# A change to a kernel

A Trainium2 kernel in raw Bass. Each change is traced through the code before it is run; then its result is given, and at the end why.

## The inputs

From the reference program:

~~~python
D_MODEL = 1024
BATCH = 1
SEQ = 512
DEPTH = 2
DEC_BATCH = 8
DEC_SEQ = 1
PAST_LEN = 2048
PAGE_SIZE = 128
N_HEADS = 8
N_KV_HEADS = 2
KV_GROUP = N_HEADS // N_KV_HEADS
ATTN_WIDTH = D_MODEL // 2
HEAD_DIM = ATTN_WIDTH // N_HEADS
ROPE_THETA = 500000.0
N_IDX_HEADS = 8
IDX_DIM = 64
TOPK_MAX = 256
Q_BLOCK = 128
POOL_WINDOWS = (2, 4, 8, 16)
N_POOL_GROUPS = len(POOL_WINDOWS)
POOL_WIDTH = D_MODEL - ATTN_WIDTH
POOL_GROUP_DIM = POOL_WIDTH // N_POOL_GROUPS
POOL_BUF = max(POOL_WINDOWS) - 1
D_FF = 2816
CONV_WIDTH = 3
RMS_EPS = 1e-6
SPLIT_SIZES = (ATTN_WIDTH, N_KV_HEADS * HEAD_DIM, N_KV_HEADS * HEAD_DIM,
               N_IDX_HEADS * IDX_DIM, IDX_DIM, N_IDX_HEADS, POOL_WIDTH)
IN_WIDTH = sum(SPLIT_SIZES)
kernel_name = "hymba_dsa_pool_convffn_step"
_drawn_inputs = setup_inputs
def setup_inputs(seed: int = 0) -> dict:
    key = jax.random.key(seed)
    ks = jax.random.split(key, 24)
    n_pages = PAST_LEN // PAGE_SIZE
    n_phys = (DEC_BATCH * n_pages * 5) // 4
    f32 = jnp.float32
    nrm = lambda k, shape, s=1.0: jax.random.normal(k, shape, f32) * s
    gain = lambda k: 1.0 + 0.05 * jax.random.normal(k, (DEPTH, D_MODEL), f32)
    page_table = jax.random.permutation(ks[7], n_phys)[:DEC_BATCH * n_pages].reshape(DEC_BATCH, n_pages).astype(jnp.int32)
    return {
        'x_prompt': nrm(ks[0], (BATCH, SEQ, D_MODEL)),
        'x_sample': nrm(ks[1], (DEC_BATCH, DEC_SEQ, D_MODEL)),
        'cache_k': nrm(ks[2], (DEPTH, n_phys, PAGE_SIZE, N_KV_HEADS, HEAD_DIM)),
        'cache_v': nrm(ks[3], (DEPTH, n_phys, PAGE_SIZE, N_KV_HEADS, HEAD_DIM)),
        'cache_idx_k': nrm(ks[4], (DEPTH, n_phys, PAGE_SIZE, IDX_DIM)),
        'state_pool': nrm(ks[5], (DEPTH, DEC_BATCH, POOL_BUF, POOL_WIDTH)),
        'state_conv': nrm(ks[6], (DEPTH, DEC_BATCH, CONV_WIDTH - 1, D_FF)),
        'page_table': page_table,
        'g_pre_mix': gain(ks[8]),
        'w_in': nrm(ks[9], (DEPTH, D_MODEL, IN_WIDTH), D_MODEL ** -0.5),
        'w_pool': nrm(ks[10], (DEPTH, N_POOL_GROUPS, POOL_GROUP_DIM, POOL_GROUP_DIM), POOL_GROUP_DIM ** -0.5),
        'pool_scale': 1.0 + 0.1 * nrm(ks[11], (DEPTH, POOL_WIDTH)),
        'w_out': nrm(ks[12], (DEPTH, D_MODEL, D_MODEL), D_MODEL ** -0.5),
        'g_post_mix': gain(ks[13]),
        'g_pre_ffn': gain(ks[14]),
        'w_gate': nrm(ks[15], (DEPTH, D_MODEL, D_FF), D_MODEL ** -0.5),
        'w_val': nrm(ks[16], (DEPTH, D_MODEL, D_FF), D_MODEL ** -0.5),
        'conv_w': nrm(ks[17], (DEPTH, CONV_WIDTH, D_FF), 0.5),
        'conv_b': nrm(ks[18], (DEPTH, D_FF), 0.02),
        'w_down': nrm(ks[19], (DEPTH, D_FF, D_MODEL), D_FF ** -0.5),
        'g_post_ffn': gain(ks[20]),
    }
def setup_inputs(seed=0):
    import zlib
    import numpy as np
    out = dict(_drawn_inputs(seed))
    spreads = {}
    factors = {'conv_b': 2.801}
    for name, (base, spread) in spreads.items():
        noise = np.random.default_rng([zlib.crc32(name.encode()), seed]).standard_normal(out[name].shape)
        drawn = base * np.exp(spread * noise) if base else spread * noise
        out[name] = __import__('jax').numpy.asarray(drawn.astype(out[name].dtype))
    for name, factor in factors.items():
        out[name] = (out[name] * factor).astype(out[name].dtype)
    return out
~~~

## The kernel

This version passes the check below. Parts that the changes do not touch are left out, as marked.

~~~python
from contextlib import ExitStack
import numpy as np
import concourse.bass as bass
from concourse import mybir
F32 = mybir.dt.float32
BF16 = mybir.dt.bfloat16
I32 = mybir.dt.int32
ALU = mybir.AluOpType
ACT = mybir.ActivationFunctionType
AX = mybir.AxisListType
P = 128
D_MODEL, SEQ, DEPTH, NB = 1024, 512, 2, 8
PAST, PAGE = 2048, 128
N_PHYS = 160
N_HEADS, HD = 8, 64
TOPK_P, TOPK_S = 128, 256
WINDOWS = (2, 4, 8, 16)
POOL_BUF = 15
D_FF = 2816
EPS = 1e-6
ROPE_THETA = 500000.0
Q0, K0, V0, QI0, KI0, XP0, IN_WIDTH = 0, 512, 640, 768, 1280, 1352, 1864
KD = D_MODEL // P
NF = D_FF // P
TOK = SEQ + NB
HT = TOK // 2
NT = SEQ // P
NPG = PAST // PAGE
NPP = NPG // 2
KVW = 328
NEG = -3.0e38
TAKEN = -3.3e38
KEYS_BEFORE = {1: 0, 2: 256, 3: 640}
KEYS_ALL = 1152
_CONST = [("ident", P), ("ones", P), ("cosT", TOK), ("sinT", TOK), ("cosN", 40), ("sinN", 40), ("rot", P),
# ... lines 36 to 42 left out
NCONST = _n
def constants():
    c = np.zeros((P, NCONST), np.float32)
    def put(name, a, rows=P):
        lo, hi = CO[name]
        c[:rows, lo:hi] = a
# ... lines 49 to 55 left out
    ct, st, rot = np.ones((P, TOK)), np.zeros((P, TOK)), np.zeros((P, P))
# ... lines 57 to 91 left out
    lo, hi = CO["bits"]
# ... lines 93 to 96 left out
QI_T, XP_T, Q_T, PM_T, WO_T, GV_T = 0, 4, 8, 12, 16, 24
DN_T = GV_T + 2 * NF
TILES = DN_T + KD
EVAC_GATE = 24
EVAC_DN = EVAC_GATE + NF
EVACS = EVAC_DN + KD
C_WO, C_GV = 8, 12
C_DN = C_GV + NF
CHUNKS = C_DN + KD
CHUNK_DMAS = {0: 3, 1: 1, 2: 1, 3: 1, 4: 1, 5: 4, 6: 4, 7: 1, 8: 3, 9: 3, 10: 3, 11: 3}
def dmas_before(c):
    return sum(CHUNK_DMAS.get(i, 2 if i < C_DN else 1) for i in range(c % 2, c + 1, 2))
SLOT_DMAS = (dmas_before(CHUNKS - 2), dmas_before(CHUNKS - 1))
UNITS = NT * N_HEADS
BITS = 31
def build(nc, A, O, scratch):
    ctx = ExitStack()
    class Signal:
        def __init__(self, name, per):
            self.sem, self.per = ctx.enter_context(nc.semaphore(name)), per
        def __call__(self, rnd, n):
            return self.sem, rnd * self.per + n
    class Steps(Signal):
        def begin(self, rnd):
            self.rnd, self.n = rnd, 0
        def add(self, ins):
            ins.then_inc(self.sem, 1)
            self.n += 1
        def last(self):
            return self(self.rnd, self.n)
        def end(self):
            assert self.n == self.per, (self.sem, self.n)
    with ctx:
        def sb(name, shape, dt=F32):
            return ctx.enter_context(nc.sbuf_tensor(name, shape, dt))
        C = sb("C", [P, NCONST])
        def const(name, rows=P):
            lo, hi = CO[name]
            return C[0:rows, lo:hi]
# ... lines 136 to 142 left out
        W = sb("W", [P, 2, NF * P])
        vec_rows = sb("vec_rows", [P, P])
        V = sb("V", [P, P])
# ... lines 146 to 148 left out
        NAT = sb("NAT", [P, 5, KVW])
# ... lines 150 to 152 left out
        WI = sb("WI", [P, 5, 8])
        QQ = sb("QQ", [P, 8 * TOK])
        qiT = QQ[:, 0:4 * TOK].rearrange("p (k t) -> p k t", k=4)
        qT = QQ[:, 4 * TOK:].rearrange("p (k t) -> p k t", k=4)
        conv_rows = QQ[0:16, 0:D_FF]
        QZ = sb("QZ", [P, 2, TOK])
        SQ = sb("SQ", [P, 4, TOK])
        RB = SQ[:, :, 0:SEQ]
        SQ0 = SQ[:, 0, :]
        ix = SQ0[0:16, 0:256].rearrange("p (w b i) -> p w b i", w=2, b=NB)
        ixf = SQ0[0:16, 256:384].rearrange("p (b i) -> p b i", b=NB)
        ixi = SQ0[0:16, 384:512].bitcast(I32).rearrange("p (b i) -> p b i", b=NB)
        sc2 = SQ[:, 1, 0:P]
        pT2 = SQ[:, 1, P:2 * P].rearrange("p (t c) -> p t c", t=2)
        QC = sb("QC", [P, 2, TOK])
        TS = sb("TS", [P, TOK])
        rstd = sb("rstd", [P, TOK])
        SEL = sb("SEL", [P, 3 * KEYS_ALL])
        SCT, WK, NOT = (SEL[:, i * KEYS_ALL:(i + 1) * KEYS_ALL] for i in range(3))
        M8 = sb("M8", [P, 8])
        XPb = sb("XPb", [P, 4, POOL_BUF + SEQ])
        XS = sb("XS", [P, 4, NB])
        G = SEL[:, 0:2 * 522].rearrange("p (a t) -> p a t", a=2)
        CV = SEL[:, 1044:1044 + 2 * TOK].rearrange("p (a t) -> p a t", a=2)
        GE = SEL[:, 2084:2084 + 2 * TOK].rearrange("p (a t) -> p a t", a=2)
        CVO = QQ[32:42, 0:D_FF]
        POUT, POUT2 = QZ[0:15, 0, 0:512], QZ[0:NB, 1, 0:512]
        S, S2, J, J2, SA, PA = (yR[0:64, 6144 + 257 * i:6401 + 257 * i] for i in range(6))
        posI = yR[:, 7686:8070].bitcast(I32).rearrange("p (a c) -> p a c", a=3)
        IK = yR[:, 0:64 * P].rearrange("p (j d) -> p j d", j=64)
        KG = yR[:, 0:16 * P].rearrange("p (j d) -> p j d", j=16)
        VG = yR[:, 2048:4096].rearrange("p (j d) -> p j d", j=16)
        KTS = yR[:, 4096:6144].rearrange("p (j d) -> p j d", j=16)
        DIFF = yR[:, 8192:8192 + 4 * TOK].rearrange("p (g t) -> p g t", g=4)
        OA = yR[:, 8192:9216].bitcast(BF16).rearrange("p (c i) -> p c i", i=16)
        OB = yR[:, 9216:11264].bitcast(BF16).rearrange("p (c w i) -> p c w i", w=2, i=16)
        LA = moR[:, 0:4 * 527].rearrange("p (g t) -> p g t", g=4)
        LB = moR[:, 2108:2108 + 3 * 527].rearrange("p (g t) -> p g t", g=3)
        KIS = moR[:, 0:1024].rearrange("p (a t) -> p a t", a=2)
        SW = moR[:, 1024:2048]
        ARS = moR[:, 0:1024].rearrange("p (a t) -> p a t", a=2)
        ARP = moR[:, 1024:3072].rearrange("p (a t) -> p a t", a=4)
        ART = moR[:, 3072:4096].rearrange("p (a t) -> p a t", a=2)
        att = sb("att", [P, 4, 4])
        PT = sb("PT", [P, NB, NPG], I32)
# ... lines 198 to 210 left out
        IDX = sb("IDX", [P, NB, 2], I32)
# ... lines 212 to 215 left out
        ps = ctx.enter_context(nc.psum_tensor("ps", [P, 8, 512], F32))
        def main(g):
            return ps[:, 2 * (g % 2):2 * (g % 2) + 2, 0:HT]
        def halves(ap):
            return ap.rearrange("p (f t) -> p f t", f=2)
# ... lines 221 to 242 left out
        evac = Signal("evac", EVACS)
# ... lines 244 to 251 left out
        sel_ready = Signal("sel_ready", 3)
# ... lines 253 to 260 left out
        sT_mm = Signal("sT_mm", 2)
        sT_ev = Signal("sT_ev", 1)
# ... lines 263 to 311 left out
        passed = {e.engine: Signal(f"passed{i}", 0) for i, e in
                  enumerate((nc.sync, nc.gpsimd, nc.tensor, nc.scalar, nc.vector))}
        ffn_step = Steps("ffn_step", 4)
        pool_step = Signal("pool_step", 1)
        def gain(a, k):
            return V[:, 8 * a + k:8 * a + k + 1]
        G_PRE_MIX, G_POST_MIX, G_PRE_FFN, G_POST_FFN = range(4)
        def wslot(c):
            return W[:, c % 2, :]
        def pair_w(c):
            return wslot(c)[:, 0:2048].rearrange("p (k n) -> p k n", k=KD)
        x_rows = yR[:, 0:NT * D_MODEL].rearrange("p (t d) -> p t d", t=NT)
        xs_rows = yR[0:NB, 4096:4096 + D_MODEL]
        def wait_alone(eng, sem, value):
            eng.wait_ge(sem, value)
            eng.sem_inc(passed[eng.engine].sem, 1)
        block = ctx.enter_context(nc.Block())
        @block.sync
        def _(sp):
            sp.dma_start(C[:, :], A["consts"]).then_inc(const_in.sem, 16)
            sp.dma_start(PT[:, :, :].rearrange("p b j -> p (b j)"),
                         A["page_table"].rearrange("b j -> (b j)").partition_broadcast(P)).then_inc(const_in.sem, 16)
            sp.dma_start(x_rows, A["x_prompt"][0].rearrange("(t p) d -> p t d", p=P)).then_inc(x_in.sem, 16)
            sp.dma_start(xs_rows, A["x_sample"][:, 0, :]).then_inc(x_in.sem, 16)
            def layer(l):
                w_in = A["w_in"][l].rearrange("(k p) n -> p k n", p=P)
                def load(c):
                    s = w_in_slot[c % 2].sem
                    if c == 0:
                        d = wslot(0)[:, 0:KD * KVW].rearrange("p (k n) -> p k n", k=KD)
                        sp.dma_start(d[:, :, 0:128], w_in[:, :, K0:K0 + 128]).then_inc(s, 16)
                        sp.dma_start(d[:, :, 128:200], w_in[:, :, KI0:KI0 + 72]).then_inc(s, 16)
                        sp.dma_start(d[:, :, 200:328], w_in[:, :, V0:V0 + 128]).then_inc(s, 16)
# ... lines 345 to 418 left out
                def gate_value(i, slot):
                    d = W[:, slot, 0:2048].rearrange("p (a k n) -> p a k n", a=2, k=KD)
                    for a, name in enumerate(("w_gate", "w_val")):
                        sp.dma_start(d[:, a], A[name][l].rearrange("(k p) (i n) -> p k i n", p=P, n=P)[:, :, i, :]
                                     ).then_inc(w_in_slot[slot].sem, 16)
# ... lines 424 to 450 left out
        def _(gp):
# ... lines 452 to 456 left out
            def cos_part(l, j):
                wait_alone(gp, *evac(l, (QI_T if j < 4 else Q_T - 4) + j + 1))
                if j >= 2:
                    wait_alone(gp, *rope_done(l, j - 1))
                nc.gpsimd.tensor_tensor(QC[:, j % 2, :], QZ[:, j % 2, :], const("cosT"), ALU.mult
                                        ).then_inc(qc_ready.sem, 1)
            def add_updates(l, at):
                for k in range(KD):
                    wait_alone(gp, *upd(l, at + k + 1))
                    nc.gpsimd.tensor_tensor(xT[:, k, :], xT[:, k, :], mo[:, k, :], ALU.add
                                            ).then_inc(x_ready.sem, 1)
            def layer(l):
# ... lines 469 to 476 left out
                for j in range(4):
                    cos_part(l, j)
                wait_alone(gp, *evac(l, Q_T))
                wait_alone(gp, *stok_ready(l, 2))
                wait_alone(gp, *sdot_mm(l, 17))
# ... lines 482 to 514 left out
        def _(pe):
# ... lines 516 to 526 left out
            def squares(l, n, k):
                for f in range(2):
                    last = mm(ps[:, 4 + f, 0:HT], ones, SQ[:, k % 4, f * HT:(f + 1) * HT],
                              start=(k == 0), stop=(k == KD - 1))
                last.then_inc(sq_used.sem, 1)
            def arrived(l, c):
                pe.wait_ge(*w_in_slot[c % 2](l, 16 * dmas_before(c)))
            def product(g, lhsT, rhs, nk, extras=None, before=None):
                for k in range(nk):
                    if before:
                        before(k)
                    for f in range(2):
                        last = mm(ps[:, 2 * (g % 2) + f, 0:HT], lhsT(k), rhs[:, k, f * HT:(f + 1) * HT],
                                  start=(k == 0), stop=(k == nk - 1))
                    if extras and k % 2 == 1 and k < nk - 1:
                        extras.pop(0)()
                last.then_inc(tile_done.sem, 1)
                if extras:
                    extras.pop(0)()
            def layer(l):
# ... lines 547 to 561 left out
                for t in range(5):
                    m, bank = (P, t) if t < NT else (NB, 6)
                    pe.wait_ge(*(evac(l, 0) if t < NT else prep_ev(l, 3)))
                    for k in range(KD):
                        if t == 0:
# ... lines 567 to 569 left out
                    last.then_inc(kv_mm.sem, 1)
                def tile8(g, c, u, rhs=hT, **kw):
                    product(g, lambda k: pair_w(c)[:, k, u * P:(u + 1) * P], rhs, KD, **kw)
                def partner(j):
                    pe.wait_ge(*evac(l, (QI_T if j < 4 else Q_T - 4) + j + 1))
                    if j == 0:
                        pe.wait_ge(*kv_ev(l, 5))
                        pe.wait_ge(*kt_ev(l, 4))
                    elif j == 4:
                        pe.wait_ge(*sw_used(l, 8))
                    else:
                        pe.wait_ge(*rot_used(l, j))
                    for f in range(2):
                        last = mm(ps[:, 6 + f, 0:HT], const("rot"), QZ[:, j % 2, f * HT:(f + 1) * HT],
                                  start=True, stop=True)
                    last.then_inc(rot_mm.sem, 1)
                for j in range(4):
                    if j % 2 == 0:
                        arrived(l, 1 + j // 2)
                    pe.wait_ge(*(kv_ev(l, 2 + 2 * j) if j < 2 else evac(l, j - 1)))
                    tile8(QI_T + j, 1 + j // 2, j % 2)
                    if j == 1:
# ... lines 592 to 606 left out
                for d in range(24):
# ... lines 608 to 614 left out
                    mm(ps[:, 4 + d % 2, 0:P * (t + 1)], qiT[rows, h // 2, t * P:(t + 1) * P],
                       kiT[rows, 0:P * (t + 1)], start=True, stop=True).then_inc(dot_mm.sem, 1)
                pe.wait_ge(*rot_used(l, 4))
                mm(ps[:, 6, 0:32], const("swap"), qiT[:, 0:4, SEQ:TOK], start=True, stop=True
                   ).then_inc(qib_mm.sem, 1)
                pe.wait_ge(*wd_ready(l, 1))
                mm(ps[:, 7, 0:64], ones[0:8, :], wdiag[:, :, :].rearrange("p b h -> p (b h)"),
                   start=True, stop=True).then_inc(qib_mm.sem, 1)
                def page_products(g):
                    pe.wait_ge(*pg_ev(l, g + 1))
                    for i in range(4):
                        q = 4 * g + i
                        last = mm(ps[:, 6 + q // 32, 16 * (q % 32):16 * (q % 32) + 16],
                                  KIS[:, g % 2, i * P:(i + 1) * P], qib[:, q // NPP, :], start=True, stop=True)
                    last.then_inc(sdot_mm.sem, 1)
                pe.wait_ge(*pages_in(l, 16 * 64))
                for g in range(16):
                    pe.wait_ge(*(dot_relu(l, 23 + g) if g < 2 else pg_ev(l, g - 1)))
                    for i in range(4):
                        last = turn(ps[:, 4 + g % 2, i * P:(i + 1) * P], IK[:, 4 * g + i, :], ident)
                    last.then_inc(pg_mm.sem, 1)
                    if g == 1:
                        pe.wait_ge(*qib_ev(l, 5))
                    if g >= 1:
                        page_products(g - 1)
                page_products(15)
                mm(ps[0:NB, 4, 0:64], kiT[0:64, SEQ:TOK], qib[0:64, :, 0:8], start=True, stop=True
                   ).then_inc(sdot_mm.sem, 1)
                for j in range(4):
                    if j % 2 == 0:
                        arrived(l, 3 + j // 2)
                    pe.wait_ge(*evac(l, XP_T + j - 1))
                    tile8(XP_T + j, 3 + j // 2, j % 2)
                def scores_turned():
                    wait_alone(pe, *stok_ready(l, 2))
                    for e in range(2):
                        last = turn(ps[0:64, 4, e * P:(e + 1) * P], sTok[:, e:P:2], ident)
                    last.then_inc(sT_mm.sem, 1)
                    mm(ps[0:64, 5, 0:1], const("newrow", 8), snew[:, :], start=True, stop=True
                       ).then_inc(sT_mm.sem, 1)
                def count(s):
                    def go():
                        wait_alone(pe, *cnt_ready(l, s + 1))
                        mm(ps[0:64, 4 + s % 2, 300:301], const("same", 64), (cntB if s % 2 else cntA),
                           start=True, stop=True).then_inc(cnt_mm.sem, 1)
                    return go
                extras = [scores_turned] + [count(s) for s in range(1 + BITS)]
                for j in range(4):
                    if j % 2 == 0:
                        arrived(l, 5 + j // 2)
                    pe.wait_ge(*evac(l, Q_T + j - 1))
                    tile8(Q_T + j, 5 + j // 2, j % 2, extras=extras)
                    if j >= 1:
                        partner(3 + j)
                partner(7)
                pe.wait_ge(*rot_used(l, 8))
                for g in range(4):
                    turn(ps[0:15, 6, g * P:(g + 1) * P], XPb[:, g, 512:527], ident)
                for g in range(4):
                    last = turn(ps[0:NB, 7, g * P:(g + 1) * P], XS[:, g, :], ident)
                last.then_inc(pout_mm.sem, 1)
                arrived(l, 7)
                wp = wslot(7)[:, 0:512].rearrange("p (g d) -> p g d", g=4)
                for g in range(4):
                    pe.wait_ge(*evac(l, PM_T + g - 1))
                    pe.wait_ge(*diff_ready(l, 2 * g + 2))
                    for f in range(2):
                        last = mm(ps[:, 2 * (g % 2) + f, 0:HT], wp[:, g, :], DIFF[:, g, f * HT:(f + 1) * HT],
                                  start=True, stop=True)
                    last.then_inc(tile_done.sem, 1)
                    for _ in range(3):
                        if extras:
                            extras.pop(0)()
                while extras:
                    extras.pop(0)()
                def pick_a():
                    wait_alone(pe, *pick_ready(l, 2))
                    wait_alone(pe, *evac(l, WO_T))
                    mm(ps[0:64, 3, 0:1], const("same", 64), cntA, start=True, stop=True).then_inc(pick_mm.sem, 1)
                    mm(ps[0:64, 3, 1:2], const("below", 64), cntB, start=True, stop=True).then_inc(pick_mm.sem, 1)
                def pick_b():
                    wait_alone(pe, *pick_ready(l, 3))
                    mm(ps[0:64, 3, 2:3], const("below", 64), cntA, start=True, stop=True).then_inc(pick_mm.sem, 1)
                    mm(ps[0:64, 3, 3:4], const("newto", 64), J[:, 256:257], start=True, stop=True
                       ).then_inc(pick_mm.sem, 1)
                def pick_c():
                    wait_alone(pe, *pick_ready(l, 4))
                    for g in range(2):
                        last = turn(ps[:, 3, P + 64 * g:P + 64 * g + 64], S2[:, g * P:(g + 1) * P],
                                    ident[0:64, 0:64])
                    last.then_inc(pos_mm.sem, 1)
                def pick_d():
                    wait_alone(pe, *hot_ready(l, 1))
                    for b in range(NB):
                        for g in range(2):
                            for pp in range(NPP):
                                c = 64 * g + NPP * b + pp
                                last = mm(ps[0:16, 3, 256 + 32 * b:288 + 32 * b], OA[:, c, :],
                                          OB[:, c, :, :].rearrange("p w i -> p (w i)"),
                                          start=(g == 0 and pp == 0), stop=(g == 1 and pp == NPP - 1))
                    last.then_inc(list_mm.sem, 1)
                picks = {1: pick_a, 3: pick_b, 5: pick_c, 9: pick_d}
                def scores(i):
                    t, h = divmod(i, N_HEADS)
                    rows = slice(64 * (h // 4), 64 * (h // 4) + 64)
                    if i == 0:
                        pe.wait_ge(*rope_done(l, 8))
                        pe.wait_ge(*evac(l, WO_T))
                    if i >= 3:
                        pe.wait_ge(*qk_used(l, i - 2))
                    mm(ps[:, i % 3, 0:P * (t + 1)], qT[rows, h % 4, t * P:(t + 1) * P],
                       kT[rows, 0:P * (t + 1)], start=True, stop=True).then_inc(qk_mm.sem, 1)
                def turn_probs(i):
                    t = i // N_HEADS
                    pe.wait_ge(*prob_ready(l, i + 1))
                    if i >= 2:
                        pe.wait_ge(*pt_ev(l, i - 1))
                    for kt in range(t + 1):
                        last = turn(ps[:, 4 + i % 2, kt * P:(kt + 1) * P], ARP[:, i % 4, kt * P:(kt + 1) * P], ident)
                    last.then_inc(pt_mm.sem, 1)
# ... lines 735 to 773 left out
                mm(ps[0:64, 3, 400:408], qb[:, :, :].rearrange("p b h -> p (b h)"), kT[:, SEQ:TOK],
                   start=True, stop=True).then_inc(qs_mm.sem, 1)
                wait_alone(pe, *sp_ready(l, 2))
                for t in range(2):
# ... lines 778 to 792 left out
                for m in range(KD):
                    if m % 2 == 0:
                        arrived(l, C_WO + m // 2)
                    if m >= 2:
                        pe.wait_ge(*evac(l, WO_T + m - 1))
                        squares(l, 1, m - 2)
                    tile8(WO_T + m, C_WO + m // 2, m % 2)
                for k in (6, 7):
                    pe.wait_ge(*evac(l, WO_T + k + 1))
                    squares(l, 1, k)
                for k in range(KD):
                    pe.wait_ge(*sq_ready(l, KD + k + 1))
                    squares(l, 2, k)
                def gate_value(i, r, u, first):
# ... lines 807 to 809 left out
                    def h_there(k):
                        pe.wait_ge(*h_ready(l, KD + k + 1))
                    pe.wait_ge(*evac(l, i + EVAC_GATE))
                    product(0, lambda k: w[:, 0, k, :], hT, KD, before=h_there if first and u == 0 else None)
                    if first and u == 0:
                        pe.wait_ge(*evac(l, GV_T))
                    else:
                        pe.wait_ge(*val_used(l, i))
                    product(1, lambda k: w[:, 1, k, :], hT, KD)
                    pe.wait_ge(*evac(l, i + EVAC_GATE + 1))
                    if not first:
                        pe.wait_ge(*co_ev(l, i - 1))
# ... lines 822 to 827 left out
                for m in range(KD):
                    arrived(l, C_DN + m)
                    if m < 2:
                        pe.wait_ge(*val_used(l, NF))
                        pe.wait_ge(*evac(l, EVAC_DN))
                    else:
                        pe.wait_ge(*evac(l, EVAC_DN + m - 1))
                        squares(l, 3, m - 2)
                    c = C_DN + m
                    product(DN_T + m, lambda k: wslot(c)[:, k * P:(k + 1) * P], yT, NF)
                for k in (6, 7):
                    pe.wait_ge(*evac(l, EVAC_DN + k + 1))
                    squares(l, 3, k)
            with pe.Fori(0, DEPTH) as l:
# ... lines 842 to 853 left out
        def _(act):
            def copy(out, in_):
                return nc.scalar.activation(out, in_, ACT.Copy)
# ... lines 857 to 861 left out
            def roots(l, n):
                for f in range(2):
                    act.wait_ge(*var_ready(l, 2 * n + f + 1))
                    r = rstd[:, f * HT:(f + 1) * HT]
                    nc.scalar.activation(r, r, ACT.Sqrt).then_inc(root_ready.sem, 1)
            def squares_of_x(l, n):
                for k in range(KD):
                    act.wait_ge(*x_ready(l, 4 * n + k + 1))
                    if k >= 4:
                        act.wait_ge(*sq_used(l, KD * n + k - 3))
                    nc.scalar.activation(SQ[:, k % 4, :], xT[:, k, :], ACT.Square).then_inc(sq_ready.sem, 1)
            def output_tile(l, n, g, k):
                act.wait_ge(*tile_done(l, g + 1))
                if k >= 4:
                    act.wait_ge(*sq_used(l, KD * n + k - 3))
                copy(halves(mo[:, k, :]), main(g))
                nc.scalar.activation(halves(SQ[:, k % 4, :]), main(g), ACT.Square).then_inc(evac.sem, 1)
            def layer(l):
                act.wait_ge(*prep_mm(l, 1))
# ... lines 881 to 891 left out
                def q_copy(j, g):
                    act.wait_ge(*tile_done(l, g + 1))
                    if j >= 2:
                        act.wait_ge(*rot_mm(l, j - 1))
                        act.wait_ge(*qc_ready(l, j - 1))
                    copy(halves(QZ[:, j % 2, :]), main(g)).then_inc(evac.sem, 1)
                q_copy(0, QI_T)
                q_copy(1, QI_T + 1)
# ... lines 900 to 920 left out
                heads = "p b (j two) -> p two j b"
                lo, hi = slice(0, 64), slice(64, 128)
                low = q[lo, :, 0:8].rearrange(heads, two=2)
                high = q[hi, :, 8:16].rearrange(heads, two=2)
                swapped = ps[:, 6, 0:32].rearrange("p (j b) -> p j b", j=4)
                copy(low[:, 0], qiT[lo, :, SEQ:TOK]).then_inc(qib_ev.sem, 1)
                copy(low[:, 1], swapped[lo]).then_inc(qib_ev.sem, 1)
                copy(high[:, 1], qiT[hi, :, SEQ:TOK]).then_inc(qib_ev.sem, 1)
                copy(high[:, 0], swapped[hi]).then_inc(qib_ev.sem, 1)
                act.wait_ge(*qib_mm(l, 2))
                copy(wbc[:, :, :].rearrange("p b h -> p (b h)"), ps[:, 7, 0:64]).then_inc(qib_ev.sem, 1)
                for g in range(16):
                    act.wait_ge(*pg_mm(l, g + 1))
                    if g >= 2:
                        act.wait_ge(*sdot_mm(l, g - 1))
                    copy(KIS[:, g % 2, :], ps[:, 4 + g % 2, :]).then_inc(pg_ev.sem, 1)
                for j in range(4):
                    act.wait_ge(*tile_done(l, XP_T + j + 1))
                    X = ps[:, 2 * (j % 2):2 * (j % 2) + 2, :]
                    copy(XPb[:, j, POOL_BUF:POOL_BUF + HT], X[:, 0, 0:HT])
                    copy(XPb[:, j, POOL_BUF + HT:], X[:, 1, 0:SEQ - HT])
                    copy(XS[:, j, :], X[:, 1, SEQ - HT:HT]).then_inc(evac.sem, 1)
                act.wait_ge(*sT_mm(l, 1))
                copy(S[:, 0:256].rearrange("p (r e) -> p e r", e=2),
                     ps[0:64, 4, 0:256].rearrange("p (e r) -> p e r", e=2)).then_inc(sT_ev.sem, 1)
                for j in range(4):
                    q_copy(4 + j, Q_T + j)
                act.wait_ge(*pout_mm(l, 1))
                act.wait_ge(*qc_ready(l, 8))
                copy(POUT[0:15, :], ps[0:15, 6, :])
                copy(POUT2[:, :], ps[0:NB, 7, :]).then_inc(pout_ev.sem, 1)
                for g in range(4):
                    act.wait_ge(*tile_done(l, PM_T + g + 1))
                    nc.scalar.activation(halves(hT[:, 4 + g, :]), main(g), ACT.Copy, scale=V[:, 32 + g:33 + g]
                                         ).then_inc(evac.sem, 1)
                act.wait_ge(*rope_done(l, 8))
                copy(qb[lo, :, 0:4].rearrange("p b j -> p j b"), qT[lo, :, SEQ:TOK]).then_inc(qib_ev.sem, 1)
                copy(qb[hi, :, 4:8].rearrange("p b j -> p j b"), qT[hi, :, SEQ:TOK]).then_inc(qib_ev.sem, 1)
                def exponentials(i):
                    n = P * (1 + i // N_HEADS)
                    act.wait_ge(*neg_max(l, i + 1))
                    if i >= 4:
                        act.wait_ge(*pt_mm(l, i - 3))
                    a = att[:, i % 4, :]
                    nc.scalar.activation(ARP[:, i % 4, 0:n], ARS[:, i % 2, 0:n], ACT.Exp, bias=a[:, 0:1],
                                         accum_out=a[:, 1:2]).then_inc(exp_done.sem, 1)
                def probs_copied(i):
                    n = P * (1 + i // N_HEADS)
                    act.wait_ge(*pt_mm(l, i + 1))
                    if i >= 2:
                        act.wait_ge(*pv_mm(l, i - 1))
                    copy(ART[:, i % 2, 0:n], ps[:, 4 + i % 2, 0:n]).then_inc(pt_ev.sem, 1)
# ... lines 973 to 1009 left out
                def gate_tile(i, u, first):
                    act.wait_ge(*tile_done(l, i * 2 + GV_T + 1))
                    if not first:
                        act.wait_ge(*conv_done(l, i - 1))
                        act.wait_ge(*co_mm(l, i - 1))
                    copy(halves(G[:, u, 2:522]), main(0)).then_inc(evac.sem, 1)
                    act.wait_ge(*conv_done(l, i + 1))
                    if not first:
# ... lines 1018 to 1040 left out
        def _(dve):
# ... lines 1042 to 1054 left out
            def inverse_root(l, n):
                dve.wait_ge(*sq_used(l, KD * (n + 1)))
                for f in range(2):
                    ts(rstd[:, f * HT:(f + 1) * HT], ps[:, 4 + f, 0:HT], 1.0 / D_MODEL, EPS, ALU.mult, ALU.add
                       ).then_inc(var_ready.sem, 1)
                for f in range(2):
                    r = rstd[:, f * HT:(f + 1) * HT]
                    dve.wait_ge(*root_ready(l, 2 * n + f + 1))
                    nc.vector.reciprocal(r, r).then_inc(rstd_ready.sem, 1)
                dve.wait_ge(*rstd_ready(l, 2 * n + 2))
            def normed(l, n, a):
                inverse_root(l, n)
                for k in range(KD):
                    stt(hT[:, k, :], xT[:, k, :], gain(a, k), rstd[:, :], ALU.mult, ALU.mult).then_inc(h_ready.sem, 1)
            def update(l, n, a):
                inverse_root(l, n)
                for k in range(KD):
                    stt(mo[:, k, :], mo[:, k, :], gain(a, k), rstd[:, :], ALU.mult, ALU.mult).then_inc(upd.sem, 1)
            def layer(l):
                st = dve_step
                st.begin(l)
                def then_wait(ins):
                    st.add(ins)
                    wait_alone(dve, *st.last())
                dve.wait_ge(*prep_ev(l, 3))
                normed(l, 0, G_PRE_MIX)
# ... lines 1081 to 1088 left out
                st.add(tt(r4[2], x2, c, ALU.mult))
                then_wait(tt(r4[3], x1, s, ALU.mult))
                tt(x1, r4[0], r4[1], ALU.subtract)
                tt(x2, r4[2], r4[3], ALU.add).then_inc(nat_ready.sem, 1)
                ts(WI[:, :, :], NAT[:, :, 192:200], 8 ** -0.5, None, ALU.mult).then_inc(nat_ready.sem, 1)
                dve.wait_ge(*nat_ready(l, 2))
                tt(wdiag[:, :, :], WI[0:8, 4, :].unsqueeze(1).broadcast_to([8, NB, 8]),
                   ident[0:8, 0:8].unsqueeze(2).broadcast_to([8, NB, 8]), ALU.mult).then_inc(wd_ready.sem, 1)
                def rope(j):
                    dst = qiT[:, j, :] if j < 4 else qT[:, j - 4, :]
                    dve.wait_ge(*rot_mm(l, j + 1))
                    if j:
                        dve.wait_ge(*rope_done(l, j))
                    tt(halves(TS[:, :]), ps[:, 6:8, 0:HT], halves(const("sinT")), ALU.mult).then_inc(rot_used.sem, 1)
                    dve.wait_ge(*rot_used(l, j + 1))
                    dve.wait_ge(*qc_ready(l, j + 1))
                    tt(dst, TS[:, :], QC[:, j % 2, :], ALU.add).then_inc(rope_done.sem, 1)
                for j in range(4):
                    rope(j)
                for d in range(24):
                    t, h = 1 + d // 8, d % 8
                    n = P * (t + 1)
                    sc = SCT[:, KEYS_BEFORE[t]:KEYS_BEFORE[t] + n]
                    dve.wait_ge(*dot_relu(l, d + 1))
                    if h:
                        dve.wait_ge(*dot_acc(l, d))
                    stt(sc, RB[:, d % 4, 0:n], WI[:, t, h:h + 1],
                        sc if h else const("mask")[:, 384 - P * t:384 - P * t + n],
                        ALU.mult, ALU.add).then_inc(dot_acc.sem, 1)
                wait_alone(dve, *dot_acc(l, 24))
                def choose(t, r):
                    lo, n = KEYS_BEFORE[t], P * (t + 1)
                    left = (SCT if r == 0 else WK)[:, lo:lo + n]
                    then_wait(nc.vector.max(M8[:, :], left))
                    then_wait(nc.vector.match_replace(WK[:, lo:lo + n], M8[:, :], left, TAKEN))
                    if r == TOPK_P // 8 - 1:
                        tt(NOT[:, lo:lo + n], WK[:, lo:lo + n], SCT[:, lo:lo + n], ALU.is_ge
                           ).then_inc(sel_ready.sem, 1)
                for t in (1, 2):
                    for r in range(TOPK_P // 8):
                        choose(t, r)
                dve.wait_ge(*sdot_mm(l, 17))
                dve.wait_ge(*qib_ev(l, 5))
                for b in range(NB):
                    stt(SW[:, P * b:P * b + P].rearrange("p (j h) -> p j h", h=8),
                        ps[:, 6 + b // 4, P * (b % 4):P * (b % 4) + P].rearrange("p (j h) -> p j h", h=8), 0.0,
                        wbc[:, b:b + 1, :].broadcast_to([P, 16, 8]), ALU.max, ALU.mult).then_inc(sw_used.sem, 1)
                stt(sdot[:, :], ps[0:8, 4, 0:64], 0.0, wdiag[:, :, :].rearrange("p b h -> p (b h)"),
                    ALU.max, ALU.mult).then_inc(sw_used.sem, 1)
                dve.wait_ge(*sw_used(l, 9))
                nc.vector.tensor_reduce(sTok[:, :], SW.rearrange("p (c h) -> p c h", h=8), AX.X, ALU.add
                                        ).then_inc(stok_ready.sem, 1)
                nc.vector.tensor_reduce(snew[:, :], sdot[:, :], AX.X, ALU.add).then_inc(stok_ready.sem, 1)
                cand = candI[:, 0:1].bitcast(F32)
                thr = cols[:, 7:8]
                def count(s):
                    src, by = (S, 0.0) if s == 0 else (S2, cand)
                    ts(J[:, :], src[:, :], by, None, ALU.is_ge, ALU.add, accum_out=(cntB if s % 2 else cntA)
                       ).then_inc(cnt_ready.sem, 1)
                def counted(s):
                    return ps[0:64, 4 + s % 2, 300:301]
                def bits_start():
                    dve.wait_ge(*sT_ev(l, 1))
                    dve.wait_ge(*sT_mm(l, 2))
                    then_wait(tt(S[:, 256:257], ps[0:64, 5, 0:1], const("newneg", 64), ALU.add))
                    count(0)
                def bits_sign():
                    dve.wait_ge(*cnt_mm(l, 1))
                    then_wait(ts(cols[:, 8:9], counted(0), float(TOPK_S), -2.0, ALU.is_lt, ALU.mult))
                    st.add(ts(sgn, cols[:, 8:9], 1.0, None, ALU.add))
                    then_wait(ts(kth, cols[:, 8:9], -(PAST + 1 - 2 * TOPK_S + 1) / 2.0, float(TOPK_S),
                                 ALU.mult, ALU.add))
                    st.add(ts(S2[:, 0:256], S[:, 0:256], sgn, None, ALU.mult))
                    st.add(stt(S2[:, 256:257], ps[0:64, 5, 0:1], sgn, const("newneg", 64), ALU.mult, ALU.add))
                    then_wait(nc.vector.tensor_copy(candI[:, 0:1], const("bits", 64).bitcast(I32)[:, 30:31]))
                    count(1)
                def bit(s):
                    b = BITS - s
                    bits = const("bits", 64).bitcast(I32)
                    dve.wait_ge(*cnt_mm(l, s + 1))
                    then_wait(ts(candI[:, 1:2], counted(s), kth, float(1 << b), ALU.is_lt, ALU.mult))
                    if b:
                        then_wait(stt(candI[:, 0:1], candI[:, 1:2], bits[:, b - 1:b], candI[:, 0:1],
                                      ALU.bitwise_or, ALU.bitwise_xor))
                        count(s + 1)
                    else:
                        then_wait(tt(candI[:, 0:1], candI[:, 1:2], candI[:, 0:1], ALU.bitwise_xor))
                        then_wait(tt(thr, cand, sgn, ALU.mult))
                steps = [bits_start, bits_sign] + [lambda s=s: bit(s) for s in range(1, BITS + 1)]
                def pooled(g):
                    w = WINDOWS[g]
                    res = (LA[:, 0], LB[:, 0], LA[:, 2], LB[:, 2])[g]
                    edge = const("edge")[:, POOL_BUF * g:POOL_BUF * (g + 1)]
                    if g == 0:
                        dve.wait_ge(*sums_ready(l, 4))
                        dve.wait_ge(*evac(l, Q_T))
                    then_wait(tt(res[:, 15:30], res[:, 15:30], edge, ALU.mult))
                    stt(DIFF[:, g, 0:SEQ], res[:, 15:527], 1.0 / w, XPb[:, g, 15:527], ALU.mult, ALU.subtract
                        ).then_inc(diff_ready.sem, 1)
                    stt(DIFF[:, g, SEQ:TOK], XS[:, g, :], 1.0 / w - 1.0, prevs[:, 8 * g:8 * g + 8],
                        ALU.mult, ALU.add).then_inc(diff_ready.sem, 1)
                for r in range(TOPK_P // 8):
                    choose(3, r)
                    for _ in range(2):
                        if steps:
                            steps.pop(0)()
                    for j in {4: (4,), 6: (5,), 7: (6, 7)}.get(r, ()):
                        rope(j)
                    if r == 7:
                        for g in range(4):
                            pooled(g)
                while steps:
                    steps.pop(0)()
                def pick_a():
                    ts(J[:, :], S[:, :], thr, None, ALU.is_gt, ALU.add, accum_out=cntA).then_inc(pick_ready.sem, 1)
                    ts(J2[:, :], S[:, :], thr, None, ALU.is_equal, ALU.add, accum_out=cntB
                       ).then_inc(pick_ready.sem, 1)
                def pick_b():
                    dve.wait_ge(*pick_mm(l, 2))
                    dve.wait_ge(*pick_ready(l, 2))
                    st.add(ts(need, ps[0:64, 3, 0:1], -1.0, float(TOPK_S), ALU.mult, ALU.add))
                    then_wait(nc.vector.tensor_copy(offs, ps[0:64, 3, 1:2]))
                    then_wait(nc.vector.tensor_tensor_scan(S2[:, :], J2[:, :], J2[:, :], offs, ALU.add, ALU.bypass))
                    then_wait(stt(S2[:, :], S2[:, :], need, J2[:, :], ALU.is_le, ALU.mult))
                    then_wait(tt(J[:, :], J[:, :], S2[:, :], ALU.add))
                    ts(J2[:, 0:256], J[:, 0:256], 1.0, None, ALU.mult, ALU.add, accum_out=cntA
                       ).then_inc(pick_ready.sem, 1)
                def pick_c():
                    dve.wait_ge(*pick_mm(l, 4))
                    st.add(nc.vector.tensor_copy(snegc, ps[0:64, 3, 3:4]))
                    then_wait(nc.vector.tensor_copy(offs, ps[0:64, 3, 2:3]))
                    then_wait(nc.vector.tensor_tensor_scan(S2[:, 0:256], J[:, 0:256], J[:, 0:256], offs,
                                                           ALU.add, ALU.bypass))
                    tt(S2[:, 0:256], S2[:, 0:256], J[:, 0:256], ALU.mult).then_inc(pick_ready.sem, 1)
                def pick_d():
                    dve.wait_ge(*pos_mm(l, 1))
                    then_wait(ts(posI[:, 0, :], ps[:, 3, P:2 * P], -1.0, None, ALU.add))
                    st.add(ts(posI[:, 1, :], posI[:, 0, :], 4, None, ALU.arith_shift_right))
                    then_wait(ts(posI[:, 2, :], posI[:, 0, :], 15, None, ALU.bitwise_and))
                    iota = const("iota16").unsqueeze(1).broadcast_to([P, P, 16])
                    def wide(ap):
                        return ap.unsqueeze(2).broadcast_to([P, P, 16])
                    st.add(tt(OA[:, :, :], wide(posI[:, 1, :]), iota, ALU.is_equal))
                    then_wait(tt(OB[:, :, 1, :], wide(posI[:, 2, :]), iota, ALU.is_equal))
                    then_wait(tt(OB[:, :, 0, :], OB[:, :, 1, :], wide(phys[:, :, :, :].rearrange("p g b j -> p (g b j)")),
                                 ALU.mult))
                    ts(OB[:, :, 1, :], OB[:, :, 1, :], const("tok"), None, ALU.mult).then_inc(hot_ready.sem, 1)
                def pick_e():
                    dve.wait_ge(*list_ev(l, 1))
                    then_wait(stt(ixf[:, :, :], ix[:, 0], float(PAGE), ix[:, 1], ALU.mult, ALU.add))
                    ts(ixi[:, :, :], ixf[:, :, :], base[0:16, :], None, ALU.add).then_inc(list_ready.sem, 1)
                picks = {0: pick_a, 2: pick_b, 4: pick_c, 6: pick_d, 14: pick_e}
                def masked(i):
# ... lines 1242 to 1255 left out
                def normalised(i):
                    n = P * (1 + i // N_HEADS)
                    dve.wait_ge(*exp_done(l, i + 1))
                    then_wait(nc.vector.reciprocal(att[:, i % 4, 2:3], att[:, i % 4, 1:2]))
                    ts(ARP[:, i % 4, 0:n], ARP[:, i % 4, 0:n], att[:, i % 4, 2:3], None, ALU.mult
                       ).then_inc(prob_ready.sem, 1)
                dve.wait_ge(*sel_ready(l, 3))
                for i in range(UNITS + 1):
                    if i < UNITS:
# ... lines 1265 to 1270 left out
                dve.wait_ge(*qs_ev(l, 2))
                then_wait(tt(tmp8[:, :], ps[0:64, 3, 400:408], const("diag", 64), ALU.mult))
                then_wait(nc.vector.tensor_reduce(SA[:, 256:257], tmp8[:, :], AX.X, ALU.add))
                then_wait(ts(cols[:, 9:10], snegc, -NEG, NEG, ALU.mult, ALU.add))
                st.add(tt(SA[:, 256:257], SA[:, 256:257], cols[:, 9:10], ALU.add))
                then_wait(stt(SA[:, 255:256], snegc, NEG, SA[:, 255:256], ALU.mult, ALU.add))
                nc.vector.tensor_reduce(sm[:, 0:1], SA[:, :], AX.X, ALU.max, negate=True).then_inc(ss_ready.sem, 1)
                dve.wait_ge(*se_ready(l, 1))
                then_wait(nc.vector.reciprocal(sm[:, 2:3], sm[:, 1:2]))
                ts(PA[:, :], PA[:, :], sm[:, 2:3], None, ALU.mult).then_inc(sp_ready.sem, 1)
                dve.wait_ge(*sp_ready(l, 1))
                ts(pnd[:, :], const("diag", 64), PA[:, 256:257], None, ALU.mult).then_inc(sp_ready.sem, 1)
                st.add(ts(base[:, :], base[:, :], float(N_PHYS * PAGE), None, ALU.add))
                update(l, 1, G_POST_MIX)
# ... lines 1285 to 1289 left out
                def conv_tile(i, u, rnd, first):
# ... lines 1291 to 1297 left out
                    g, cv = G[:, u, :], CV[:, u, :]
                    dve.wait_ge(*evac(l, i + (EVAC_GATE + 1)))
                    if not first:
                        dve.wait_ge(*gelu_done(l, i - 1))
# ... lines 1302 to 1322 left out
_SHAPES = {
# ... lines 1324 to 1331 left out
def kernel(**inputs):
# ... lines 1333 to 1337 left out
    A = {n[3:]: nc.dram_tensor(n, a.shape, mybir.dt.from_np(a.dtype), kind="ExternalInput").ap()
         for n, a in arrays.items()}
    O = {n: nc.dram_tensor(f"out_{n}", s, F32, kind="ExternalOutput").ap() for n, s in _SHAPES.items()}
    scratch = nc.dram_tensor("slot_lists", (NB, TOPK_S), I32, kind="Internal").ap()
# ... lines 1342 to 1345 left out
~~~

## The check

Each version is built for the chip and then run in the instruction-level simulator with its race detector on. The run must end, and the outputs must be finite and agree with the reference within bounds. A version can fail by a data race, a semaphore race, a deadlock, NaN or inf, wrong values, a read of memory that it has not written, or a refusal by the build. The simulator fills memory that was never written with NaN and refuses most reads of bytes that still belong to an earlier tile. The race detector takes semaphore waits and drains, with what follows from them, as order. Queue order serves between TensorE's matmuls and transposes, except in the row-tile case below; on another engine it does not order a compute instruction's write after an earlier compute instruction's read, whatever the distance. It also counts as data races, when nothing orders them, two engines on one PSUM bank and 32-partition quadrant, reads included; two matmuls from different row tiles of one tiling mode into one bank and quadrant; and two Pool instructions in which different Q7 cores both read or both write the same 16 partitions, the cores being counted from each operand's start partition. A wait on an engine's compute instruction covers its earlier compute instructions. Most reads of SBUF or PSUM bytes last written under another tensor's name are refused, padding included.

## Change 1, to the kernel above

~~~diff
--- before.py
+++ after.py
@@ -169,7 +169,7 @@
         rstd = sb("rstd", [P, TOK])
         SEL = sb("SEL", [P, 3 * KEYS_ALL])
         SCT, WK, NOT = (SEL[:, i * KEYS_ALL:(i + 1) * KEYS_ALL] for i in range(3))
-        M8 = sb("M8", [P, 8])
+        M8 = sb("M8", [P, 2, 8])
         XPb = sb("XPb", [P, 4, POOL_BUF + SEQ])
         XS = sb("XS", [P, 4, NB])
         G = SEL[:, 0:2 * 522].rearrange("p (a t) -> p a t", a=2)
@@ -640,11 +640,6 @@
                 page_products(15)
                 mm(ps[0:NB, 4, 0:64], kiT[0:64, SEQ:TOK], qib[0:64, :, 0:8], start=True, stop=True
                    ).then_inc(sdot_mm.sem, 1)
-                for j in range(4):
-                    if j % 2 == 0:
-                        arrived(l, 3 + j // 2)
-                    pe.wait_ge(*evac(l, XP_T + j - 1))
-                    tile8(XP_T + j, 3 + j // 2, j % 2)
                 def scores_turned():
                     wait_alone(pe, *stok_ready(l, 2))
                     for e in range(2):
@@ -661,12 +656,19 @@
                 extras = [scores_turned] + [count(s) for s in range(1 + BITS)]
                 for j in range(4):
                     if j % 2 == 0:
+                        arrived(l, 3 + j // 2)
+                    pe.wait_ge(*evac(l, XP_T + j - 1))
+                    tile8(XP_T + j, 3 + j // 2, j % 2, extras=extras)
+                for j in range(4):
+                    if j % 2 == 0:
                         arrived(l, 5 + j // 2)
                     pe.wait_ge(*evac(l, Q_T + j - 1))
                     tile8(Q_T + j, 5 + j // 2, j % 2, extras=extras)
                     if j >= 1:
                         partner(3 + j)
                 partner(7)
+                for step in extras:
+                    step()
                 pe.wait_ge(*rot_used(l, 8))
                 for g in range(4):
                     turn(ps[0:15, 6, g * P:(g + 1) * P], XPb[:, g, 512:527], ident)
@@ -682,11 +684,7 @@
                         last = mm(ps[:, 2 * (g % 2) + f, 0:HT], wp[:, g, :], DIFF[:, g, f * HT:(f + 1) * HT],
                                   start=True, stop=True)
                     last.then_inc(tile_done.sem, 1)
-                    for _ in range(3):
-                        if extras:
-                            extras.pop(0)()
-                while extras:
-                    extras.pop(0)()
+                l = pe.snap(l)
                 def pick_a():
                     wait_alone(pe, *pick_ready(l, 2))
                     wait_alone(pe, *evac(l, WO_T))
@@ -1116,17 +1114,32 @@
                         sc if h else const("mask")[:, 384 - P * t:384 - P * t + n],
                         ALU.mult, ALU.add).then_inc(dot_acc.sem, 1)
                 wait_alone(dve, *dot_acc(l, 24))
-                def choose(t, r):
+                def best(t, r):
                     lo, n = KEYS_BEFORE[t], P * (t + 1)
                     left = (SCT if r == 0 else WK)[:, lo:lo + n]
-                    then_wait(nc.vector.max(M8[:, :], left))
-                    then_wait(nc.vector.match_replace(WK[:, lo:lo + n], M8[:, :], left, TAKEN))
-                    if r == TOPK_P // 8 - 1:
-                        tt(NOT[:, lo:lo + n], WK[:, lo:lo + n], SCT[:, lo:lo + n], ALU.is_ge
-                           ).then_inc(sel_ready.sem, 1)
-                for t in (1, 2):
-                    for r in range(TOPK_P // 8):
-                        choose(t, r)
+                    st.add(nc.vector.max(M8[:, t % 2, :], left))
+                    return st.last()
+                def taken(t, r):
+                    lo, n = KEYS_BEFORE[t], P * (t + 1)
+                    left = (SCT if r == 0 else WK)[:, lo:lo + n]
+                    st.add(nc.vector.match_replace(WK[:, lo:lo + n], M8[:, t % 2, :], left, TAKEN))
+                    return st.last()
+                def chosen(t):
+                    lo, n = KEYS_BEFORE[t], P * (t + 1)
+                    tt(NOT[:, lo:lo + n], WK[:, lo:lo + n], SCT[:, lo:lo + n], ALU.is_ge
+                       ).then_inc(sel_ready.sem, 1)
+                found, left = [None, None], [None, None]
+                for r in range(TOPK_P // 8):
+                    for i, t in enumerate((1, 2)):
+                        if left[i]:
+                            wait_alone(dve, *left[i])
+                        found[i] = best(t, r)
+                    for i, t in enumerate((1, 2)):
+                        wait_alone(dve, *found[i])
+                        left[i] = taken(t, r)
+                for i, t in enumerate((1, 2)):
+                    wait_alone(dve, *left[i])
+                    chosen(t)
                 dve.wait_ge(*sdot_mm(l, 17))
                 dve.wait_ge(*qib_ev(l, 5))
                 for b in range(NB):
@@ -1188,15 +1201,19 @@
                     stt(DIFF[:, g, SEQ:TOK], XS[:, g, :], 1.0 / w - 1.0, prevs[:, 8 * g:8 * g + 8],
                         ALU.mult, ALU.add).then_inc(diff_ready.sem, 1)
                 for r in range(TOPK_P // 8):
-                    choose(3, r)
-                    for _ in range(2):
-                        if steps:
-                            steps.pop(0)()
-                    for j in {4: (4,), 6: (5,), 7: (6, 7)}.get(r, ()):
+                    if r:
+                        wait_alone(dve, *left)
+                    found = best(3, r)
+                    steps.pop(0)()
+                    wait_alone(dve, *found)
+                    left = taken(3, r)
+                    steps.pop(0)()
+                    for j in {11: (4,), 13: (5,), 15: (6, 7)}.get(r, ()):
                         rope(j)
-                    if r == 7:
-                        for g in range(4):
-                            pooled(g)
+                    if 11 <= r < 15:
+                        pooled(r - 11)
+                wait_alone(dve, *left)
+                chosen(3)
                 while steps:
                     steps.pop(0)()
                 def pick_a():
~~~

### Trace

1. The hunks, in order.
 - `M8` grows from `[P, 8]` to `[P, 2, 8]` in SBUF (32 more bytes per partition).
 - PE: the XP tile loop moves below the definitions of `scores_turned`, `count` and `extras`, and its `tile8` now gets `extras=extras`.
 - PE: after `partner(7)`, `for step in extras: step()` is added. The draining in the PM loop and the `while extras` are removed, and `l = pe.snap(l)` is added.
 - DVE: `choose` is split into `best`, `taken` and `chosen`, with t=1 and t=2 interleaved over two `M8` halves. Semaphores: `dve_step` and `sel_ready`.
 - DVE: the t=3 loop interleaves `best`, one step, `taken`, one step. `rope` moves to rounds 11, 13 and 15, and `pooled` to rounds 11 to 14.

2. `M8` halves. `best` writes `M8[:, t % 2, :]`, so t=1 uses half 1 and t=2 uses half 0. `taken(1, r)` follows `wait_alone(dve, *found[0])`, and `taken(2, r)` waits on `found[1]`. Could `best(1, r+1)` overwrite half 1 before `taken(1, r)` has read it? For r≥1 `wait_alone(dve, *left[i])` stands before it, which orders both the `M8` reuse and the read of `WK`. In round 0 `left[i]` is None and the reads are from `SCT`, complete after `wait_alone(dve, *dot_acc(l, 24))`. In the t=3 loop half 1 is reused after the final `wait_alone(dve, *left[i])` for t=1. The three WK ranges start at 0, 256 and 640 with lengths 256, 384 and 512, so they are disjoint. This part is ordered.

3. Counts on DVE. Each round still adds two `st.add` instructions per t, 32 per t over 16 rounds, as `choose` did, so `st.end()` sees the same total. `chosen` increments `sel_ready` once for each of t=1, 2, 3, giving 3. `steps` has 2 + 31 = 33 entries. The t=3 loop pops two per round, 32 in all, never from an empty list, and the `while` takes the last.

4. Names. `best` and `taken` each make a local `left`, so the outer `left` list or tuple does not collide with them. In the t=3 loop `left` is first used at r=1, after `left = taken(3, 0)`. No unbound name appears.

5. PE extras, counted. `extras = [scores_turned] + [count(s) for s in range(1 + BITS)]` has 1 + 32 = 33 entries. `product` pops one when `k % 2 == 1 and k < nk - 1`; with nk = KD = 8 that is k = 1, 3, 5, and one more after `last.then_inc(tile_done.sem, 1)`. That is four per tile: 16 over the XP tiles, 16 over the Q tiles, and one left for the new `for step in extras`. Every entry runs once.

6. First extras. In XP tile 0, `arrived(l, 3)` and `evac(l, XP_T - 1)` = `evac(l, 3)` are waited for. At k=1 `scores_turned` waits on `stok_ready(l, 2)`. Does DVE need anything from the XP tiles to give that? Its `tensor_reduce` pair follows `sdot_mm(l, 17)` and `qib_ev(l, 5)`, all of which precede the XP loop on PE. So this wait can be met. The transposes write bank 4 and the `newrow` product bank 5. DVE's last bank 4 reader, the `sdot` instruction, is covered by `sw_used(l, 9)` before `stok_ready`, and ACT's last copies of banks 4 and 5 by `pg_ev(l, 16)` inside `page_products(15)`. No conflict there.

7. Second extra, still in XP tile 0. At k=3 PE runs `count(0)`: `wait_alone(pe, *cnt_ready(l, s + 1))`, that is `cnt_ready(l, 1)`. Who increments it? Only DVE's `count(s)`, with `.then_inc(cnt_ready.sem, 1)`; the first is called from `bits_start`. That function begins with `dve.wait_ge(*sT_ev(l, 1))`.

8. Who increments `sT_ev`? ACT, in `copy(S[:, 0:256]..., ps[0:64, 4, 0:256]...).then_inc(sT_ev.sem, 1)`. Could ACT reach it while PE stands at k=3 of XP tile 0? ACT's program, unchanged by the diff, has before it:
 `for j in range(4): act.wait_ge(*tile_done(l, XP_T + j + 1))` followed by the XPb and XS copies.
 With XP_T = 4, the first trip needs `tile_done(l, 5)`. Four `tile_done` increments came from the QI tiles. The fifth is attached to the last matmul of XP tile 0, at k=7, after the `count(0)` wait in PE's program.

9. The circle with numbers, layer 0:
 - PE at XP tile 0, k=3, waits for `cnt_ready` ≥ 1, which is 0.
 - DVE in the t=3 loop, r=0: `best(3, 0)` is issued and `steps.pop(0)()` is `bits_start`, waiting for `sT_ev` ≥ 1, which is 0.
 - ACT waits for `tile_done` ≥ 5, which is 4.
 Each engine's stream is in order and a wait blocks all that follows. The Trainium skill's hang guide names an unsatisfiable set of semaphore waits as a usual cause of a kernel hang, and this is one.

10. Could a different increment release one? GpSimd's printed waits at that point include `evac(l, Q_T)`, which counts the XP evacuations that ACT has not made, so it cannot help. Before the change the extras started in the Q tiles, after all four XP tiles had been issued, so `tile_done(l, 8)` could reach ACT and `sT_ev` could follow. The move removed that order. No later XP trip or Q trip is reached.

11. Remaining places. The moved ropes need `rot_mm(l, 5)` and later from `partner(4)` on; the moved pooling needs `evac(l, Q_T)`. Both sit beyond the stall. `pe.snap(l)` turns a register into a value for PE; the type of the loop variable of `pe.Fori` is not shown, so no refusal is claimed. The removed PM draining carried only the `cnt_ready` waits inside each count, and these now sit in the final `for`. The DVE `sel_ready` consumers still wait for 3.

12. Weighing. The DVE interleaving is ordered by its waits and no race appears before the stall on the printed lines. The circle PE → DVE → ACT → PE holds on every schedule in the first layer. The forecast is a hang, met when PE stops in XP tile 0 before its fourth pair of matmuls has completed the tile.

Verdict before the run: it deadlocks (chance of passing: 2 in 100).

### Result

The version deadlocked.

~~~text
DeadlockException: Deadlock detected!
simulate(): machine quiescent with 8 timeline(s) still parked — deadlock:
  Core 0: ACT waits for PE, PE waits for DVE, DVE waits for ACT.
  The program has branches, so an instruction said to be still to come may never run.
  Core 0: ACT is stuck at I-3805 (Activation, kernel.py:854): tile_done (Sem122) is 4 and must be >= 5. PE I-1176 (Matmult, kernel.py:539) adds 1 on each pass of its loop, and PE is stuck in that loop at I-1603; 39 more instructions would add to it.
  Core 0: PE is stuck at I-1603 (EventSemaphore, just before kernel.py:653): cnt_ready (Sem143) is 0 and must be >= 1. DVE I-4979 (TensorScalarPtr, kernel.py:1159) would add 1, but comes 4 instructions after I-4973, where DVE is stuck; 31 more instructions would add to it.
  Core 0: DVE is stuck at I-4973 (EventSemaphore, just before kernel.py:1166): sT_ev (Sem142) is 0 and must be >= 1. ACT I-3827 (Activation, kernel.py:854) would add 1, but comes 15 instructions after I-3805, where ACT is stuck.
  Core 0: SP is stuck at I-174 (EventSemaphore, just before kernel.py:353): tile_done (Sem122) is 4 and must be >= 6. PE I-1176 (Matmult, kernel.py:539) adds 1 on each pass of its loop, and PE is stuck in that loop at I-1603; 39 more instructions would add to it.
  Core 0: PL is stuck at I-691 (EventSemaphore, just after kernel.py:461): evac (Sem123) is 4 and must be >= 8. ACT I-3544 (Activation, kernel.py:854) adds 1 on ea
~~~

## Trying a fix

Steps 7 to 9 found this: PE waits for `cnt_ready` 1, DVE for `sT_ev` 1, ACT for `tile_done` 5. A repair that keeps the early extras must give `sT_ev` without an XP tile: ACT's `S` copy goes before its XP loop. The cut PL entry is downstream.

~~~diff
--- before.py
+++ after.py
@@ -933,4 +933,7 @@
                         act.wait_ge(*sdot_mm(l, g - 1))
                     copy(KIS[:, g % 2, :], ps[:, 4 + g % 2, :]).then_inc(pg_ev.sem, 1)
+                act.wait_ge(*sT_mm(l, 1))
+                copy(S[:, 0:256].rearrange("p (r e) -> p e r", e=2),
+                     ps[0:64, 4, 0:256].rearrange("p (e r) -> p e r", e=2)).then_inc(sT_ev.sem, 1)
                 for j in range(4):
                     act.wait_ge(*tile_done(l, XP_T + j + 1))
@@ -939,7 +942,4 @@
                     copy(XPb[:, j, POOL_BUF + HT:], X[:, 1, 0:SEQ - HT])
                     copy(XS[:, j, :], X[:, 1, SEQ - HT:HT]).then_inc(evac.sem, 1)
-                act.wait_ge(*sT_mm(l, 1))
-                copy(S[:, 0:256].rearrange("p (r e) -> p e r", e=2),
-                     ps[0:64, 4, 0:256].rearrange("p (e r) -> p e r", e=2)).then_inc(sT_ev.sem, 1)
                 for j in range(4):
                     q_copy(4 + j, Q_T + j)
~~~

`scores_turned` at k=1 raises `sT_mm` before `count(0)`, so ACT can now fill `S` and release DVE. `S` overlays `IK`, whose page transposes precede `sT_mm` on PE. The rounds fit: `rope(4)` follows step 23, and PE reaches `partner(4)` after `count(22)`. The remaining risk is `pooled(0)` preceding `rope(5)`: it is safe if GpSimd makes its sums before the later cosine parts, which is likely but left out. Chance of passing: 84 in 100.

The patched version passed the check.

The pass confirms the reordered `S` copy together with change 1; it was not run on a chip. The patch cures the fault: ACT no longer needs an XP tile before it raises `sT_ev`. On the printed lines it gives up no overlap, since `scores_turned` already precedes the end of XP tile 0 on PE. The forecast's order of GpSimd's sums was a guess at left-out lines. The pass shows no stall there; the lines themselves stay unprinted.

## Why change 1 failed

The deciding rule comes from the code's waits and the message: an engine's stream does not pass an unmet wait, so a wait may not stand ahead of work that its own answer needs. Before the change the extras began in the Q tiles, after every XP tile had been issued, so ACT's order was safe. A chip would likely hang too, since the Trainium skill's overview says engines synchronise only through semaphores, and its hang guide lists unsatisfiable waits as a cause; not run.

The trace in hindsight. The forecast of a hang was right, and steps 7 to 9 decided it. Step 10's `evac(l, Q_T)` also matches: PL stands at 4 with 8 needed.

Step 12 has one false phrase, "before its fourth pair of matmuls has completed the tile": the wait follows the fourth pair, k=0 to 3, and the eighth pair completes the tile. Step 5's recount holds: 33 entries, 16 + 16 popped, one left. Step 11 contradicts it in saying that the waits of the removed PM draining "now sit in the final `for`": of the 17 counts drained there before, `count(15)` to `count(31)`, 16 now sit in the Q tiles and only `count(31)` in the final `for`.

Step 11 left `pe.snap(l)` open; the first run reached simulation, so the build did not refuse it, and the patched version keeps the line and passes. The first run stopped before the moved ropes, the pooling and most t=3 rounds; the patched version runs through them with no stall or race reported.

To carry over. When waits are moved earlier in one engine's program, follow each back through every producing engine's program order, and check that none first needs work that the waiting engine issues only after that wait.
